# A change to a kernel

A Trainium2 kernel in raw Bass. Each change is traced through the code before it is run; then its result is given, and at the end why.

## The inputs

From the reference program:

~~~python
D_MODEL = 1024
BATCH = 1
SEQ = 512
DEPTH = 2
GRID_W = 64
CTX_LEN = 256
N_EVEN = (DEPTH + 1) // 2
N_ODD = DEPTH // 2
RMS_EPS = 1e-6
POOL_WIDTH = D_MODEL // 2
POOL_WINDOWS = (2, 4, 8, 16)
POOL_GROUP = POOL_WIDTH // len(POOL_WINDOWS)
HG_WIDTH = D_MODEL // 2
HG_HEAD_DIM = 128
HG_HEADS = HG_WIDTH // HG_HEAD_DIM
HG_CHUNK = 64
AB_IN = POOL_WIDTH + 5 * HG_WIDTH
AB_MIX = POOL_WIDTH + HG_WIDTH
ATT_HEAD_DIM = 128
ATT_HEADS = D_MODEL // ATT_HEAD_DIM
ATT_KV_HEADS = 2
ATT_GROUP = ATT_HEADS // ATT_KV_HEADS
ATT_IN = (ATT_HEADS + 2 * ATT_KV_HEADS) * ATT_HEAD_DIM
Q_BLOCK = 128
ROPE_THETA = 10000.0
FFN_HIDDEN = ((8 * D_MODEL + 3 * 256 - 1) // (3 * 256)) * 256
F32 = jnp.float32
N_A_LAYERS = DEPTH // 2
N_B_LAYERS = DEPTH - N_A_LAYERS
GATED_NORM_EPS = 1e-5
SSM_EXPAND = 2
SSM_D_INNER = SSM_EXPAND * D_MODEL
SSM_HEAD_DIM = 64
SSM_N_HEADS = SSM_D_INNER // SSM_HEAD_DIM
SSM_N_GROUPS = 8
SSM_D_STATE = 128
SSM_CONV = 4
SSM_CHUNK = 128
FFN_DIM = 2816
def setup_inputs(seed=0):
    out = dict(first_inputs(seed))
    for name, value in second_inputs(seed + 1).items():
        if name != "x":
            out[name + "_2"] = value
    return out
def setup_inputs(seed=0):
    import zlib
    import numpy as np
    out = dict(_drawn_inputs(seed))
    spreads = {}
    factors = {'norm_g': 2.796,
     'hg_lower': 8.0,
     'hg_onorm_g': 8.0,
     'att_qnorm_g': 8.0,
     'att_knorm_g': 8.0,
     'a_norm_2': 4.427,
     'ssm_conv_b_2': 4.906,
     'ssm_d_2': 200.0,
     'ssm_norm_2': 6.759,
     'kv_norm_2': 8.0,
     'b_norm_2': 8.0,
     'ffn_norm_2': 6.104}
    for name, (base, spread) in spreads.items():
        noise = np.random.default_rng([zlib.crc32(name.encode()), seed]).standard_normal(out[name].shape)
        drawn = base * np.exp(spread * noise) if base else spread * noise
        out[name] = __import__('jax').numpy.asarray(drawn.astype(out[name].dtype))
    for name, factor in factors.items():
        out[name] = (out[name] * factor).astype(out[name].dtype)
    return out
~~~

## The kernel

This version passes the check below. Parts that the changes do not touch are left out, as marked.

~~~python
import numpy as np
import concourse.bass as bass
from concourse import mybir
from contextlib import ExitStack
P = 128
D = 1024
ND = D // P
TL, TC = 512, 256
TA = TL + TC
HID = 2816
NH = HID // P
EPS = 1e-6
GEPS = 1e-5
RAW, SPL = 4, 2
KC = 11
NBANK = 4
CH = 128
NCH = TA // CH
HEADS = 4
LEVELS = (1, 2, 4, 8, 16, 32, 64)
DI = 2048
NG = 8
NSH = 32
SCALE = float(P) ** -0.5
# ... lines 25 to 42 left out
def upto(taken, n, seed=0):
    return taken[0], taken[1] + n + seed
# ... lines 45 to 47 left out
    def take(self, name, n):
        if name not in self.sems:
            self.sems[name], self.at[name] = self.make(name), 0
        base = self.at[name]
        self.at[name] += n
        return self.sems[name], base
def build(nc, xT, ctxT, cvec, vecs, cst, ada0n, ada0, ada1, w_ab_in, w_ab_out, w_pool, w_f0u, w_f0d, w_att_in, w_att_out,
# ... lines 55 to 58 left out
    with ctx:
# ... lines 60 to 69 left out
        K = 1024
# ... lines 71 to 82 left out
        ones = seq("ones", [P, P])
        ident = seq("ident", [P, P])
# ... lines 85 to 94 left out
        ps = [two[i // 2][:, 512 * (i % 2):512 * (i % 2) + 512] for i in range(8)]
# ... lines 96 to 101 left out
        def arena(name, shape, off, dt=f32):
            t = at(name, shape, A0 + off, dt)
            assert made[name][1] <= A0 + ARENA, name
            return t
# ... lines 106 to 115 left out
        cnt = Counts(lambda n: ctx.enter_context(nc.semaphore(n)))
# ... lines 117 to 120 left out
        mm_free = cnt.take("mm_free", 0)[0]
# ... lines 122 to 148 left out
            def dve(self, dve): pass
            def pe(self, pe): pass
# ... lines 151 to 156 left out
        third = (arena("third_hi", [P, 8, P], 132 * K, f32r), arena("third_lo", [P, 8, P], 136 * K, f32r))
# ... lines 158 to 161 left out
        class Side:
            def sp(self, sp, i, j): pass
            def act_first(self, act): pass
            def dve_first(self, dve): pass
# ... lines 166 to 176 stand in the diff
                self.side, self.gate_ctx, self.early, self.free_k = side or Side(), gate_ctx, early, free_k
                self.spl = 2 * SPL if hi_act else SPL
# ... lines 179 to 198 left out
            def sp(self, sp):
                def turn(i, a):
                    for j in range(RAW):
# ... lines 202 to 204 left out
                        sp.dma_start(w_raw[j][:, 0:self.kt], src).then_inc(raw_ready[j], 16)
# ... lines 206 to 245 left out
            def pe(self, pe):
# ... lines 247 to 281 left out
                def turn(i, a):
# ... lines 283 to 290 left out
                    for n in range(SPL if head else 0, self.per):
                        bank = self.bank(n)
                        pe.wait_ge(mm_free, self.tile0 + self.per * i + n + 1 + NBANK - self.per)
                        if isinstance(i, int) and i == 0 and n == 0 and self.first_after:
                            pe.wait_ge(mm_free, self.tile0 + 1 + NBANK - self.per + self.first_after)
                        both = self.ctx_rhs is not None and self.per * a + n >= self.ctx_from
                        first_tile = self.early is not None and not head and isinstance(i, int) and i == 0 and n == 0
                        for part in range(self.parts):
                            j = n * self.parts + part
                            s = j % self.spl
                            w_h, w_l = self.split(i, j)
# ... lines 302 to 309 stand in the diff
                                    if first_tile:
                                        pe.wait_ge(*self.early.tile_ready(k))
                                    nc.tensor.matmul(dst, w_h[:, k], hi, start=kk == 0, stop=False)
                                    nc.tensor.matmul(dst, w_h[:, k], lo, start=False, stop=False)
                                    last = nc.tensor.matmul(dst, w_l[:, k], hi, start=False,
                                                            stop=kk == self.parts * self.kt - 1)
                                    if self.free_k and isinstance(i, int) and self.per * i + n == self.tiles - 1 and k < self.kt - 1:
# ... lines 317 to 322 stand in the diff
            def act(self, act):
# ... lines 324 to 328 left out
            def round_hi(self, act, i, j):
# ... lines 330 to 332 left out
                nc.scalar.copy(s_hi[j % self.spl][:, 0:self.kt], w_raw[j][:, 0:self.kt]).then_inc(hi_done, 1)
# ... lines 334 to 337 left out
            def dve(self, dve):
                self.side.dve_first(dve)
                if self.evac_dve:
                    self.loops(dve, lambda i, a: self.evac_dve(self, dve, i, a))
                elif self.rows:
                    self.loops(dve, lambda i, a: self.rows.dve(dve, i, a))
            def tile(self, i, n):
                return SPL + self.chunk0 + RAW * i + (n + 1) * self.parts
            def bank(self, n):
                return n % NBANK if self.per == NBANK else n % 2
# ... lines 348 to 353 stand in the diff
                return (mm_free, NBANK + self.tile0 + self.tiles)
        class OutGemm(Phase):
            def __init__(self, w, parts, kt, rhs, tail, gate=None, k_gate=None, bank_gate=None, banks=(4, 5, 7, 0), t=TL,
                         ctx_rhs=None, ctx_banks=(), side=None, hi_act=False, bank_gate_at=3, led=0, after=None, third=None, third_free=None):
# ... lines 358 to 369 left out
            def place(self, c):
                g, r = divmod(c, 4 * self.parts)
                part, t = divmod(r, 4)
# ... lines 373 to 380 left out
            def ctx_out(self, t):
                return ps[self.ctx_banks[t % len(self.ctx_banks)]][:, 0:TC]
# ... lines 383 to 480 left out
            def dve(self, dve):
                for t in range(ND):
                    self.tail.dve(self, dve, t)
                    self.side.dve(dve, t, 0)
                self.tail.dve_end(dve)
# ... lines 486 to 500 left out
            def dve(self, dve, t):
                j = t - 1
                if 1 <= j:
                    dve.wait_ge(*upto(self.sq_ready, j + 1))
                    so_far = self.buf(0) if self.so_far is None else self.so_far
                    sig(nc.vector, nc.vector.tensor_tensor(self.buf(0) if j == ND - 2 else so_far, so_far, self.buf(j), ALU.add), self.sq_added)
            def pe(self, pe, t):
                out_ = ps[self.bank][:, 0:self.n]
                if t == ND - 2:
                    pe.wait_ge(*upto(self.sq_added, ND - 2))
                    nc.tensor.matmul(out_, ones[:], self.buf(0), start=True, stop=False)
                if t == ND - 1:
                    pe.wait_ge(*upto(self.sq_ready, ND))
                    nc.tensor.matmul(out_, ones[:], self.buf(t), start=False, stop=True).then_inc(self.sq_summed[0], 1)
# ... lines 515 to 519 left out
            def dve(self, g, dve, t):
                self.sum.dve(dve, t)
                dve.wait_ge(*g.tile_done(t))
                nc.vector.tensor_tensor(x[:, t], x[:, t], g.out(t), ALU.add).then_inc(mm_free, 1)
# ... lines 524 to 528 left out
            def pe(self, pe, t):
                self.sum.pe(pe, t)
# ... lines 531 to 564 left out
            def pe(self, pe, t):
                if t < ND - 1:
                    self.sum.pe(pe, t)
# ... lines 568 to 649 left out
            def pe(self, pe, t):
                self.sum.pe(pe, t)
# ... lines 652 to 756 left out
            def dve(self, g, dve, t):
                if t == ND - 1:
                    self.csum.dve(dve, t)
                super().dve(g, dve, t)
                if t < ND - 1:
                    self.csum.dve(dve, t)
            def pe(self, pe, t):
                self.sum.pe(pe, t)
                if t < ND - 1:
                    self.csum.pe(pe, t)
# ... lines 767 to 781 left out
            def dve(self, g, dve, t):
                self.sum.dve(dve, t)
            def pe(self, pe, t):
                self.sum.pe(pe, t)
# ... lines 786 to 812 left out
            def pe(self, pe):
                for k in range(self.nt):
                    pe.wait_ge(self.sq_ready[0], self.sq_ready[1] + k + 1)
                    nc.tensor.matmul(ps[6][:, 0:self.t], ones[:], self.bufs[k % 2][:, 0:self.t], start=k == 0,
                                     stop=k == self.nt - 1).then_inc(self.sq_summed[0], 1)
# ... lines 818 to 854 left out
            def ready(self, k):
                return (self.added[0], self.added[1] + k + 1)
# ... lines 857 to 890 left out
            def dve(self, dve):
                dve.wait_ge(*upto(self.c_ready, 1))
# ... lines 893 to 912 left out
            def dve(self, dve, i, a, part=0, parts=1):
                if a < self.until:
                    for q in range(part * self.per // parts, (part + 1) * self.per // parts):
                        self.rows.chunk(dve, self.first + self.per * i + q, (self.rows.m0 + self.first) // 2 + (self.per // 2) * i + q // 2, q % 2)
# ... lines 917 to 998 left out
            def pe(self, pe, t, q):
                if t == 1:
                    pe.wait_ge(*upto(self.sq, 1))
                    for k in range(ND):
                        last = nc.tensor.matmul(ps[1][:, 0:TC], ones[:], ch_sq[:, k], start=k == 0, stop=k == ND - 1)
                    last.then_inc(self.sum[0], 1)
# ... lines 1005 to 1066 left out
            def pe(self, pe, i, n):
                if (i, n) == (7, 1):
                    pe.wait_ge(*upto(self.folded, ND))
                    nc.tensor.matmul(ps[6][:], ones[:], self.acc, start=True, stop=True).then_inc(self.sum[0], 1)
# ... lines 1071 to 1107 left out
            def pe(self, pe, i, n):
                if (i, n) == (0, 2):
                    pe.wait_ge(*upto(self.sq, 1))
                    for k in range(ND):
                        last = nc.tensor.matmul(ps[6][:, 0:TC], ones[:], ch_sq[:, k], start=k == 0, stop=k == ND - 1)
                    last.then_inc(self.sum[0], 1)
# ... lines 1114 to 1212 left out
        f_ready = cnt.take("hg_f", 2 * HEADS)
        def z_evac_act(g, act, i, a):
            funcs = {0: [ACT.Copy] * 4, 1: [ACT.Silu] * 4}.get(a, [ACT.Silu, ACT.Sigmoid, ACT.Sigmoid, ACT.Copy])
            if a == 4:
                act.wait_ge(ada_used, 4 + 2 * 32)
# ... lines 1218 to 1223 stand in the diff
                nc.scalar.activation(dst[:, CTX], g.ctx_out(n), funcs[n]).then_inc(mm_free, 1)
                if a >= 2 and n >= 2:
# ... lines 1226 to 1228 left out
                    act.wait_ge(mm_free, NBANK + g.tile0 + 4 * i + n)
                    nc.scalar.activation(f, f, ACT.Identity, scale=omlv[:, d:d + 1], bias=lbv[:, d:d + 1]).then_inc(f_ready[0], 1)
# ... lines 1231 to 1244 left out
            def dve(self, dve):
                sig(nc.vector, nc.vector.tensor_tensor(small[:, 24:32], V("hg_lower", 0, 8), V("hg_lower", 8, 8), ALU.subtract), self.diff)
                dve.wait_ge(self.lb[0], self.lb[1] + 1)
                vstep(nc.vector.tensor_scalar(omlv, lbv, -1.0, 1.0, ALU.mult, ALU.add))
# ... lines 1249 to 1251 left out
        class Windows:
# ... lines 1253 to 1255 left out
            def dve(self, g, dve, turn):
                if turn == 0:
                    dve.wait_ge(phase_in, self.edges)
                    dve.wait_ge(mm_free, NBANK + g.tile0 + 4)
# ... lines 1260 to 1262 left out
                for w in (2 * turn, 2 * turn + 1):
                    u, half = z[:, w], 1 << w
                    nc.vector.tensor_copy(p_buf[2][:, 8:8 + TC], u[:, CTX])
                    vstep(nc.vector.tensor_copy(p_buf[2][:, 16 + TC:16 + TC + TL], u[:, LAT]))
                    src = 2
                    for j in range(w + 1):
                        step, dst = 1 << j, j % 2
                        n = PW - 2 * step + 1
                        vstep(nc.vector.tensor_tensor(p_buf[dst][:, 0:n], p_buf[src][:, 0:n], p_buf[src][:, step:step + n], ALU.add))
                        src = dst
                    s_ctx, s_lat = p_buf[src][:, 8 - half:8 - half + TC], p_buf[src][:, 16 + TC - half:16 + TC - half + TL]
                    for e, v in enumerate((s_ctx[:, 0:8], s_ctx[:, TC - 8:TC], s_lat[:, 0:8], s_lat[:, TL - 8:TL])):
                        last = nc.vector.tensor_tensor(v, v, p_edge[:, w, 8 * e:8 * e + 8], ALU.mult)
# ... lines 1276 to 1294 stand in the diff
                self.gate, self.windows, self.val = gate, windows, loaded(1)
# ... lines 1296 to 1302 stand in the diff
                self.rstd, self.o_read, self.gated = cnt.take("hg_rstd", n), cnt.take("hg_o_read", n), cnt.take("hg_gated", n)
# ... lines 1304 to 1307 left out
                for h in range(n + 1):
                    t = h - 1
# ... lines 1310 to 1315 stand in the diff
                    if t >= 0:
# ... lines 1317 to 1346 left out
            def chunks(self, *use):
                return self.slot(*use)[:, 0:TA].rearrange("p (c t) -> p c t", c=NCH)
            def ready(self, *use):
                return upto(self.in_ps, self.signalled.index(use) + 1)
            def freed(self, what, h, i=0):
# ... lines 1352 to 1365 left out
                return upto(self.pool_lo, self.pool_at.index(h) + 1)
# ... lines 1367 to 1406 stand in the diff
                def tail_kv(t, d):
# ... lines 1408 to 1411 left out
                    last.then_inc(self.in_ps[0], 1)
                def tail_o(t, part):
                    if part == 0:
                        open_slot("o", t)
                        pe.wait_ge(*upto(self.masked, 5 * t + 5))
                        pe.wait_ge(*upto(self.blocks, 2 * t + 2))
# ... lines 1418 to 1424 left out
                    if part:
                        last.then_inc(self.o_ready[0], 1)
                def tail_pool(g):
# ... lines 1428 to 1430 left out
                    pe.wait_ge(*upto(self.windows.ready, 4))
                    nc.tensor.matmul(dst[:, 0:512], p_w[:, g], z[:, g, 0:512], start=True, stop=True)
                    nc.tensor.matmul(dst[:, 512:TA], p_w[:, g], z[:, g, 512:TA], start=True, stop=True).then_inc(self.in_ps[0], 1)
                def tail_sum(t):
                    open_slot("sum", t)
                    dst, sq = self.slot("sum", t), z[:, 10 + 4 * t]
# ... lines 1437 to 1457 stand in the diff
                    else:
# ... lines 1459 to 1485 left out
                pe.wait_ge(*self.freed("sum", HEADS - 1))
            def keys(self, act, h):
                for d in range(2):
                    if h >= 2:
# ... lines 1490 to 1505 stand in the diff
                nc.scalar.preload_act_table_set(LN_EXP)
# ... lines 1507 to 1512 stand in the diff
                            if t >= 1:
# ... lines 1514 to 1523 stand in the diff
                    if h + 1 < HEADS:
                        self.keys(act, h + 1)
# ... lines 1526 to 1571 stand in the diff
                    nc.vector.tensor_tensor(ho, ho, z[:, 4 + t], ALU.mult).then_inc(self.gated[0], 1)
                def rest(t):
                    dve.wait_ge(*upto(self.mix_hi, t + 1))
                    nc.vector.tensor_tensor(mix_lo[4 + t][:], z[:, 11 + 4 * t], mix_hi[4 + t][:].bitcast(f32), ALU.subtract).then_inc(self.mix_lo[0], 1)
                def mask(h, l):
                    dve.wait_ge(*self.ready("level", h, l))
                    dve.wait_ge(*(upto(self.masked, 5 * h + l) if l else upto(self.diag, h + 1)))
                    m = hmask[:, l:l + 1].bitcast(mybir.dt.uint32).to_broadcast([P, NCH, P])
                    nc.vector.copy_predicated(hg_a[h % 2][:, :, :], m, self.chunks("level", h, l)).then_inc(self.masked[0], 1)
                def pool_lo(g):
                    dve.wait_ge(*upto(self.pool_hi, self.pool_at.index(g) + 1))
                    nc.vector.scalar_tensor_tensor(mix_lo[g][:], self.slot("pool", g)[:, 0:TA], V("pool_scale", g),
                                                   mix_hi[g][:].bitcast(f32), ALU.mult, ALU.subtract).then_inc(self.pool_lo[0], 1)
                def chain(t):
                    for d in range(2):
                        dve.wait_ge(*self.ready("kv", t, d))
                    dve.wait_ge(*upto(self.tree, 7 * t + 7))
                    if t >= 1:
                        dve.wait_ge(*upto(self.o_ready, t))
                    for i in range(NCH - 1):
                        for d in range(2):
# ... lines 1593 to 1596 left out
                            else:
                                last = nc.vector.tensor_copy(h_st[d][0][:], kv)
# ... lines 1599 to 1613 stand in the diff
                            rest(t - 1)
                        step(h, 1)
# ... lines 1616 to 1629 left out
                        step(h, 5)
                    if t >= 0:
# ... lines 1632 to 1640 stand in the diff
                rest(HEADS - 1)
            def prod(self, h, l, flat=False):
                n = TA >> l
                v = hg_t[:, :, TA - 2 * n:TA - n] if l else z[:, 9 + 4 * h:11 + 4 * h]
                return v if flat else v.rearrange("p d (n s) -> p d n s", s=2)
        def y_evac(dst, cdst=None):
            def act(g, act, i, a):
                for n in range(g.per):
# ... lines 1649 to 1654 left out
                    ins.then_inc(mm_free, 1)
# ... lines 1656 to 1756 left out
            def dve(self, dve):
                n = len(self.side.heads)
                self.heads(dve, 2, n - 1)
                self.q_rest(dve, 0)
                self.k_rest(dve, 0)
                self.scale(dve, n - 1)
# ... lines 1763 to 1866 left out
            def dve(self, dve, i, n):
                if (i, n) != (2, 3):
                    return
                for k in range(ND):
                    dve.wait_ge(*upto(self.hi, k + 1))
                    nc.vector.tensor_tensor(h_lo[:, k], ps[4 + k % 2][:], h_hi[:, k].bitcast(f32), ALU.subtract).then_inc(self.lo[0], 1)
# ... lines 1873 to 1880 left out
            def pe(self, pe):
                if not self.inside:
                    self.turn(pe)
# ... lines 1884 to 2005 left out
                        nc.vector.tensor_tensor(self.heads[h]["lo"], ps[6 + h % 2][:], self.heads[h]["hi"].bitcast(f32), ALU.subtract).then_inc(self.lo[0], 1)
# ... lines 2007 to 2822 left out
            def pe(self, pe):
                pe.sem_inc(chunk_done, SPL)
                pe.wait_ge(dve_step, 1)
                pe.wait_ge(const_in, 32)
# ... lines 2827 to 2830 left out
            def dve(self, dve):
                dve.wait_ge(*self.rms.done)
                for k in range(ND):
                    sig(nc.vector, nc.vector.scalar_tensor_tensor(y[:, k], x[:, k], V("final_norm", k), rstd[:], ALU.mult, ALU.mult), self.scaled)
# ... lines 2835 to 2857 left out
        AdaC(ada_bufs0, None)
# ... lines 2859 to 2866 stand in the diff
        gm = OutGemm(w_ab_out, 1, 8, lambda k: (mix_hi[k][:, LAT], mix_lo[k][:, LAT]), tail, ctx_rhs=lambda k: (mix_hi[k][:, CTX], mix_lo[k][:, CTX]),
                     k_gate=lambda k: upto(hg.pool_lo, 4) if k < 4 else upto(hg.mix_lo, k - 3), banks=(0, 1, 4), ctx_banks=(2, 3, 5), led=2, third=third, third_free=upto(hg.o_ready, HEADS - 1))
        hg.product = gm
# ... lines 2870 to 2872 left out
        def ffn_add(up, down, ap, evac, tail, early=None, first_after=0):
            g = Gemm(up, 2 * NH, 1, 8, hrhs, evac_act=evac.act, evac_dve=evac.dve, gate_k=ap and ap.tile_ready, table=ACT.Silu, early=early,
                     own=(third, fourth, fifth) if ap else (), own_after=ap and ap.total_begun, first_after=first_after)
# ... lines 2876 to 2879 left out
        gu = Gemm(w_f0u, 2 * NH, 1, 8, hrhs, evac_act=sw.act, evac_dve=sw.dve, gate_k=tail.tile_ready, table=ACT.Silu, side=rows1, peel=tuple(range(1, 11)),
                  own=(third, fourth0, fifth), own_after=tail.total_begun)
# ... lines 2882 to 2912 left out
        at_ = at1 = Attention([dict(q=(q_hi[h], z1_lo[:, h, 0:TL]), k=(k_hi[h // 4], z1_lo[:, 8 + h // 4]),
                              values=[v1[:, (h // 4) * 6 + c] for c in range(6)],
                              hi=o1_hi[h][:], lo=o1_lo[h][:]) for h in range(8)], rp, tk)
# ... lines 2916 to 2928 left out
        def conv_ffn(layer, up, down, before, r, first_after=0):
# ... lines 2930 to 2940 left out
        at_ = tk.attention = Dilated(gm, tk, ng.last_read)
        r = AddGainTail(vgain("ffn_norm", 8))
        gm = product(r, OutGemm(w_o, 1, 8, lambda k: (o2_hi[k][:], o2_lo[k][:]), r, k_gate=lambda k: upto(at_.lo, k + 1), banks=(0, 4, 5, 7), led=2))
        at_.out = gm
# ... lines 2945 to 2947 left out
        block = ctx.enter_context(nc.Block())
# ... lines 2949 to 3009 left out
    def chunks(w, kt, order=None):
        k, f = w.shape
        v = w.reshape(k // (kt * P), kt, P, f // P, P).transpose(3, 0, 2, 1, 4)
        if order is not None:
            v = v[order]
        return np.ascontiguousarray(v.reshape(-1, P, kt, P))
# ... lines 3016 to 3070 left out
~~~

## The check

Each version is built for the chip and then run in the instruction-level simulator with its race detector on. The run must end, and the outputs must be finite and agree with the reference within bounds. A version can fail by a data race, a semaphore race, a deadlock, NaN or inf, wrong values, a read of memory that it has not written, or a refusal by the build. The simulator fills memory that was never written with NaN and refuses most reads of bytes that still belong to an earlier tile.

## Change 1, to the kernel above

~~~diff
--- before.py
+++ after.py
@@ -166,11 +166,13 @@
             def act(self, act, i, q): pass
             def dve(self, dve, i, q): pass
             def pe(self, pe, i, n): pass
+            def pe_between(self, pe, i, n, part, k): pass
         class Gemm(Phase):
             def __init__(self, w, tiles, parts, kt, rhs, t=TL, ctx_rhs=None, ctx_from=0, evac_act=None, evac_dve=None,
                          peel=(), gate=None, gate_k=None, gate_c=None, rows=None, table=None, hi_act=False, side=None, gate_ctx=None,
-                         early=None, free_k=None, third=None, first_after=0, own=(), own_after=None):
+                         early=None, free_k=None, third=None, first_after=0, own=(), own_after=None, ctx_pairs=False):
                 super().__init__()
+                self.ctx_pairs = ctx_pairs
                 self.own, self.own_after = own, own_after
                 self.third, self.first_after, self.quad = third, first_after, len(own) == RAW - SPL + 1
                 self.seam_peel = tuple(sorted({1, 2, *peel})) if self.quad else None
@@ -302,8 +304,8 @@
                             pe.wait_ge(split_done, RAW + self.chunk0 + RAW * i + j + 1)
                             if both and self.gate_ctx:
                                 pe.wait_ge(*self.gate_ctx)
-                            for rhs, dst in ((self.rhs, ps[bank][:, 0:self.t]),) + (
-                                    ((self.ctx_rhs, self.ctx_out(n)),) if both else ()):
+                            for half, (rhs, dst) in enumerate(((self.rhs, ps[bank][:, 0:self.t]),) + (
+                                    ((self.ctx_rhs, self.ctx_out(n)),) if both else ())):
                                 for k in range(self.kt):
                                     kk = part * self.kt + k
                                     hi, lo = rhs(kk)
@@ -317,6 +319,8 @@
                                         last.then_inc(self.free_k, 1)
                                     if first_tile and k == 3:
                                         self.early.sum_last(pe)
+                                    if k < self.kt - 1:
+                                        self.side.pe_between(pe, i, n, half, k)
                             last.then_inc(chunk_done, 1)
                         self.side.pe(pe, i, n)
                 self.loops(pe, turn, self.seam_peel if self.quad else self.pe_peel)
@@ -348,6 +352,8 @@
             def out(self, n):
                 return ps[self.bank(n)][:, 0:self.t]
             def ctx_out(self, n):
+                if self.ctx_pairs:
+                    return ps[4 + n % 2][:, TC * (n // 2):TC * (n // 2) + TC]
                 return ps[4 + n][:, 0:TC]
             @property
             def all_read(self):
@@ -1218,6 +1224,8 @@
             if a == 4:
                 hg.keys(act, 0)
             for n in range(4):
+                if a == 5:
+                    hg.first_head(act, n)
                 act.wait_ge(chunk_done, g.tile(i, n))
                 dst = z[:, 4 * i + n]
                 nc.scalar.activation(dst[:, LAT], g.out(n), funcs[n])
@@ -1276,19 +1284,32 @@
                     vstep(last)
                     nc.vector.scalar_tensor_tensor(u[:, CTX], s_ctx, 0.5 / half, u[:, CTX], ALU.mult, ALU.subtract)
                     sig(nc.vector, nc.vector.scalar_tensor_tensor(u[:, LAT], s_lat, 0.5 / half, u[:, LAT], ALU.mult, ALU.subtract), self.ready)
-        hg_q = [[arena(f"hg_q{b}{d}", [P, TA], (6 * b + 3 * d if b else 132 + 3 * d) * K) for d in range(2)] for b in range(2)]
-        hg_k = [[arena(f"hg_k{b}{d}", [P, TA], (12 + 6 * b + 3 * d if b else 138 + 3 * d) * K) for d in range(2)] for b in range(2)]
-        hg_t = arena("hg_t", [P, 2, TA], 24 * K)
-        hg_a = [arena(f"hg_a{b}", [P, NCH, P], (30 + 3 * b) * K) for b in range(2)]
+        hg_qq = [arena(f"hg_qq{b}", [P, 2, TA], (6 if b else 132) * K) for b in range(2)]
+        hg_kk = [arena(f"hg_kk{b}", [P, 2, TA], (18 if b else 138) * K) for b in range(2)]
+        hg_q = [[hg_qq[b][:, 1 - d] for d in range(2)] for b in range(2)]
+        hg_k = [[hg_kk[b][:, d] for d in range(2)] for b in range(2)]
+        hg_kc = [arena(f"hg_kc{i}", [P, TA], 3 * i * K) for i in range(2)]
+        hg_t = arena("hg_t", [P, 2, TA], 120 * K)
+        hg_a = [arena(f"hg_a{b}", [P, NCH, P], 33 * K if b else 126 * K + 512) for b in range(2)]
         v_tok = [arena(f"v_tok{b}", [P, NCH, P], (36 + 3 * b) * K) for b in range(2)]
         k_tok = [arena(f"k_tok{d}", [P, NCH, P], (42 + 3 * d) * K) for d in range(2)]
-        h_st = [[arena(f"h_st{d}{i}", [P, P], 120 * K + 512 * (5 * d + i)) for i in range(NCH - 1)] for d in range(2)]
-        p_w = arena("p_w", [P, 4, P], 125 * K)
+        h_st = [[arena(f"h_st{d}{i}", [P, P], 12 * K + 512 * (5 * d + i)) for i in range(NCH - 1)] for d in range(2)]
+        p_w = arena("p_w", [P, 4, P], 30 * K)
         t_end = lambda b, d: small[:, 32 + 12 * b + 6 * d:38 + 12 * b + 6 * d]
         t_ends = lambda b: small[:, 32 + 12 * b:44 + 12 * b].rearrange("p (d c) -> p d c", d=2)
         mix_hi = [arena(f"mix_hi{k}", [P, TA], (48 + 3 * (k if k < 4 else 8 + 4 * (k - 4))) * K, f32r) for k in range(8)]
         mix_lo = [arena(f"mix_lo{k}", [P, TA], (48 + 3 * (4 + k if k < 3 else 10 if k == 3 else 9 + 4 * (k - 4))) * K, f32r) for k in range(8)]
         TAIL_POOL = {2: (0,), 3: (1,), 4: (2, 3)}
+        def both(v, half, n):
+            return bass.AP(v.tensor, v.offset, [list(v.ap[0]), [2 * half, n // (2 * half)], [TA + half, 2], [1, half]])
+        class FirstHead(Side):
+            def pe(self, pe, i, n):
+                if isinstance(i, int) and (i, n) == (5, 0):
+                    hg.diagonal(pe, 0)
+            def pe_between(self, pe, i, n, part, k):
+                at_ = ((1, 0, 6), (1, 1, 5), (2, 0, 2), (2, 0, 6), (2, 1, 4), (3, 0, 1), (3, 0, 6))
+                if isinstance(i, int) and i == 5 and (n, part, k) in at_:
+                    hg.level(pe, 0, at_.index((n, part, k)))
         class Hgrn(Phase):
             def __init__(self, gate, windows):
                 super().__init__()
@@ -1296,7 +1317,8 @@
                 n = HEADS
                 self.k_ready, self.q_ready = cnt.take("hg_k_ready", 2 * n), cnt.take("hg_q_ready", 2 * n)
                 self.tree = cnt.take("hg_tree", 7 * n)
-                self.stepped, self.half_in = cnt.take("hg_stepped", 14 * n), cnt.take("hg_half_read", 7 * n)
+                self.q_stepped, self.k_stepped = cnt.take("hg_stepped", 7 * n), cnt.take("hg_half_read", 7 * n)
+                self.kc = cnt.take("hg_kc", 7 * n)
                 self.diag, self.masked, self.blocks = cnt.take("hg_diag", n), cnt.take("hg_masked", 5 * n), cnt.take("hg_blocks", 2 * n)
                 self.v_read, self.k_read, self.chained = cnt.take("hg_v_read", n), cnt.take("hg_k_read", 2 * n), cnt.take("hg_chained", n)
                 self.o_ready, self.o_sq, self.sum_read = cnt.take("hg_o_ready", n), cnt.take("hg_o_sq", n), cnt.take("hg_sum_read", n)
@@ -1310,6 +1332,12 @@
                     def use(slot, *what):
                         self.place[what] = slot
                         self.uses.append(what)
+                    if h == 0:
+                        use(3, "diag", h)
+                        for l in range(7):
+                            use(3, "level", h, l)
+                        use(2, "v", h)
+                        continue
                     if h < n:
                         use(2, "diag", h)
                         use(7 * h % 2, "level", h, 0)
@@ -1367,40 +1395,46 @@
             def order(self, d):
                 return [1, 0, 5, 4, 3, 2] if d else list(range(NCH))
             def sp(self, sp):
-                sp.wait_ge(*upto(self.windows.ready, 4))
+                sp.wait_ge(*self.gate)
                 sp.dma_start(p_w[:, :, :], w_pool).then_inc(phase_in, 16)
+            def keys_of(self, h, l):
+                if h == 0:
+                    return z[:, 8 if l == 0 or l % 2 else 9]
+                return hg_kc[(7 * h + l) % 2][:, :]
+            def open_slot(self, pe, *use):
+                at_ = self.uses.index(use)
+                before = [u for u in self.uses[:at_] if self.place[u] == self.place[use]]
+                if before:
+                    pe.wait_ge(*self.freed(*before[-1]))
+                return self.chunks(*use)
+            def diagonal(self, pe, h):
+                dst, q = self.open_slot(pe, "diag", h), z[:, 8 + 4 * h]
+                pe.wait_ge(*upto(self.k_ready, 2 * h + 2))
+                for c in range(NCH):
+                    for d in range(2):
+                        last = nc.tensor.matmul(dst[:, c], hg_k[h % 2][d][:, c * CH:(c + 1) * CH], q[:, c * CH:(c + 1) * CH], start=d == 0, stop=d == 1)
+                last.then_inc(self.in_ps[0], 1)
+            def level(self, pe, h, l):
+                half, b = LEVELS[l], h % 2
+                dst = self.open_slot(pe, "level", h, l)
+                if l:
+                    pe.wait_ge(*upto(self.q_stepped, 7 * h + l))
+                else:
+                    pe.wait_ge(*upto(self.q_ready, 2 * h + 2))
+                pe.wait_ge(*upto(self.kc, 7 * h + l + 1))
+                for c in range(NCH):
+                    last = nc.tensor.matmul(dst[:, c], self.keys_of(h, l)[:, c * CH:(c + 1) * CH], both(hg_qq[b][:, 0, c * CH:(c + 1) * CH], half, CH), start=True, stop=True)
+                last.then_inc(self.in_ps[0], 1)
             def pe(self, pe):
-                pe.wait_ge(self.gate[0], self.gate[1] - 2)
-                def open_slot(*use):
-                    at_ = self.uses.index(use)
-                    before = [u for u in self.uses[:at_] if self.place[u] == self.place[use]]
-                    if before:
-                        pe.wait_ge(*self.freed(*before[-1]))
-                    return self.chunks(*use)
-                def level(h, l):
-                    half, b = LEVELS[l], h % 2
-                    dst = open_slot("level", h, l)
-                    for d in range(2):
-                        if l:
-                            pe.wait_ge(*upto(self.stepped, 14 * h + 2 * l + d - 1))
-                        else:
-                            pe.wait_ge(*upto(self.k_ready, 2 * h + d + 1))
-                            pe.wait_ge(*upto(self.q_ready, 2 * h + d + 1))
-                        for c in range(NCH):
-                            k, q = hg_k[b][d][:, c * CH:(c + 1) * CH], hg_q[b][d][:, c * CH:(c + 1) * CH]
-                            if d == 0:
-                                last = nc.tensor.matmul(dst[:, c], k, q, start=True, stop=True)
-                            else:
-                                first = lambda a: a.rearrange("p (n s t) -> p n s t", s=2, t=half)[:, :, 0]
-                                last = nc.tensor.matmul(first(dst[:, c]), k, first(q), start=True, stop=True)
-                        last.then_inc(self.in_ps[0] if d else self.half_in[0], 1)
+                open_slot = lambda *use: self.open_slot(pe, *use)
+                level = lambda h, l: self.level(pe, h, l)
                 def turned(dst, src, n):
                     for c in range(n):
                         last = nc.tensor.transpose(dst[:, c], src[:, c * CH:(c + 1) * CH], ident[:])
                     last.then_inc(self.in_ps[0], 1)
                 def tail_k(t, d):
                     dst = open_slot("k", t, d)
-                    pe.wait_ge(*upto(self.stepped, 14 * t + 13 + d))
+                    pe.wait_ge(*upto(self.k_stepped, 7 * t + 7))
                     for i, c in enumerate(self.order(d)[:-1]):
                         last = nc.tensor.transpose(dst[:, i], hg_k[t % 2][d][:, c * CH:(c + 1) * CH], ident[:])
                     last.then_inc(self.in_ps[0], 1)
@@ -1437,21 +1471,16 @@
                     pe.wait_ge(*upto(self.o_sq, t + 1))
                     nc.tensor.matmul(dst[:, 0:512], ones[:], sq[:, 0:512], start=True, stop=True)
                     nc.tensor.matmul(dst[:, 512:TA], ones[:], sq[:, 512:TA], start=True, stop=True).then_inc(self.in_ps[0], 1)
-                for h in range(HEADS + 1):
+                pe.wait_ge(*self.gate)
+                turned(open_slot("v", 0), z[:, 11], NCH)
+                for h in range(1, HEADS + 1):
                     t = h - 1
                     if h < HEADS:
-                        dst, q = open_slot("diag", h), z[:, 8 + 4 * h]
-                        pe.wait_ge(*upto(self.k_ready, 2 * h + 2))
-                        for c in range(NCH):
-                            for d in range(2):
-                                last = nc.tensor.matmul(dst[:, c], hg_k[h % 2][d][:, c * CH:(c + 1) * CH], q[:, c * CH:(c + 1) * CH], start=d == 0, stop=d == 1)
-                        last.then_inc(self.in_ps[0], 1)
+                        self.diagonal(pe, h)
                         level(h, 0)
                     if t >= 0:
                         tail_k(t, 0)
                         tail_k(t, 1)
-                    if h == 0:
-                        pe.wait_ge(*self.gate)
                     if h < HEADS:
                         level(h, 1)
                         turned(open_slot("v", h), z[:, 11 + 4 * h], NCH)
@@ -1490,16 +1519,47 @@
                         act.wait_ge(*upto(self.k_read, 2 * (h - 2) + 2))
                     act.wait_ge(*upto(f_ready, 2 * h + d + 1))
                     nc.scalar.activation(hg_k[h % 2][d][:], z[:, 9 + 4 * h + d], ACT.Identity, scale=-1.0, bias=ones[:, 0:1]).then_inc(self.k_ready[0], 1)
+            def joined(self, act, h, l):
+                if h == 0 and l == 0:
+                    act.wait_ge(*self.ready("diag", 0))
+                if h == 0 and l == 1:
+                    act.wait_ge(*self.ready("level", 0, 0))
+                if 7 * h + l >= 3:
+                    act.wait_ge(*self.ready("level", (7 * h + l - 2) // 7, (7 * h + l - 2) % 7))
+                if l:
+                    act.wait_ge(*upto(self.k_stepped, 7 * h + l))
+                    src, scale, bias = both(hg_kk[h % 2][:, 0], LEVELS[l], TA), 1.0, 0.0
+                else:
+                    src, scale, bias = both(z[:, 9 + 4 * h], 1, TA), -1.0, ones[:, 0:1]
+                dst = self.keys_of(h, l).rearrange("p (n s t) -> p n s t", s=2, t=LEVELS[l])
+                nc.scalar.activation(dst, src, ACT.Identity, scale=scale, bias=bias).then_inc(self.kc[0], 1)
+            def diagonal_out(self, act, h):
+                act.wait_ge(*self.ready("diag", h))
+                nc.scalar.copy(hg_a[h % 2][:, :, :], self.chunks("diag", h)).then_inc(self.diag[0], 1)
+            def block(self, act, h, l):
+                half, src = LEVELS[l], self.chunks("level", h, l)
+                act.wait_ge(*self.ready("level", h, l))
+                act.wait_ge(*upto(self.masked, 5 * h + 5))
+                for n in range(CH // (2 * half)):
+                    lo, hi = slice(2 * half * n, 2 * half * n + half), slice(2 * half * n + half, 2 * half * n + 2 * half)
+                    nc.scalar.copy(hg_a[h % 2][lo, :, hi], src[lo, :, hi])
+                    last = nc.scalar.copy(hg_a[h % 2][hi, :, lo], src[hi, :, lo])
+                last.then_inc(self.blocks[0], 1)
+            def first_head(self, act, n):
+                if n == 1:
+                    self.joined(act, 0, 0)
+                    act.wait_ge(*upto(self.windows.ready, 4))
+                    self.diagonal_out(act, 0)
+                    self.joined(act, 0, 1)
+                if n == 2:
+                    for l in range(2, 6):
+                        self.joined(act, 0, l)
+                if n == 3:
+                    self.joined(act, 0, 6)
+                    self.block(act, 0, 5)
+                    self.block(act, 0, 6)
             def act(self, act):
-                def block(h, l):
-                    half, src = LEVELS[l], self.chunks("level", h, l)
-                    act.wait_ge(*self.ready("level", h, l))
-                    act.wait_ge(*upto(self.masked, 5 * h + 5))
-                    for n in range(CH // (2 * half)):
-                        lo, hi = slice(2 * half * n, 2 * half * n + half), slice(2 * half * n + half, 2 * half * n + 2 * half)
-                        nc.scalar.copy(hg_a[h % 2][lo, :, hi], src[lo, :, hi])
-                        last = nc.scalar.copy(hg_a[h % 2][hi, :, lo], src[hi, :, lo])
-                    last.then_inc(self.blocks[0], 1)
+                block = lambda h, l: self.block(act, h, l)
                 def pool_hi(g):
                     act.wait_ge(*self.ready("pool", g))
                     nc.scalar.activation(mix_hi[g][:], self.slot("pool", g)[:, 0:TA], ACT.Copy, scale=V("pool_scale", g)).then_inc(self.pool_hi[0], 1)
@@ -1507,6 +1567,9 @@
                 act.wait_ge(*self.gate)
                 for h in range(HEADS + 1):
                     t = h - 1
+                    if 0 < h < HEADS:
+                        self.diagonal_out(act, h)
+                        self.joined(act, h, 1)
                     if t >= 0:
                         for d in range(2):
                             act.wait_ge(*self.ready("k", t, d))
@@ -1514,10 +1577,14 @@
                                 act.wait_ge(*upto(self.chained, t))
                             nc.scalar.copy(k_tok[d][:, 0:NCH - 1], self.chunks("k", t, d)[:, 0:NCH - 1]).then_inc(self.k_read[0], 1)
                     if h < HEADS:
+                        if h:
+                            self.joined(act, h, 2)
                         act.wait_ge(*self.ready("v", h))
                         if h >= 2:
                             act.wait_ge(*upto(self.o_ready, h - 1))
                         nc.scalar.copy(v_tok[h % 2][:, :, :], self.chunks("v", h)).then_inc(self.v_read[0], 1)
+                        if h:
+                            self.joined(act, h, 3)
                     else:
                         for g in TAIL_POOL[h]:
                             pool_hi(g)
@@ -1526,46 +1593,65 @@
                     if h < HEADS:
                         for g in TAIL_POOL.get(h, ()):
                             pool_hi(g)
+                        if h:
+                            self.joined(act, h, 4)
+                    sq = z[:, 10 + 4 * t]
                     if t >= 0:
-                        sq = z[:, 10 + 4 * t]
                         act.wait_ge(*upto(self.o_ready, t + 1))
                         sig(nc.scalar, nc.scalar.activation(sq, self.slot("o", t)[:, 0:TA], ACT.Square), self.o_sq)
+                    if 0 < h < HEADS:
+                        self.joined(act, h, 5)
+                    if t >= 0:
                         act.wait_ge(*self.ready("sum", t))
                         sig(nc.scalar, nc.scalar.activation(sq, self.slot("sum", t)[:, 0:TA], ACT.Ln, scale=1.0 / P, bias=epsv[:, 0:1]), self.sum_read)
                         nc.scalar.activation(sq, sq, ACT.Exp, scale=-0.5).then_inc(self.rstd[0], 1)
                     if h < HEADS:
-                        block(h, 5)
-                        block(h, 6)
+                        if h:
+                            self.joined(act, h, 6)
+                        if h + 1 < HEADS:
+                            self.joined(act, h + 1, 0)
+                        if h:
+                            block(h, 5)
+                            block(h, 6)
                     if t >= 0:
                         act.wait_ge(*upto(self.gated, t + 1))
                         nc.scalar.copy(mix_hi[4 + t][:], z[:, 11 + 4 * t]).then_inc(self.mix_hi[0], 1)
+            def queries(self, dve, h):
+                for d in range(2):
+                    if h >= 2:
+                        dve.wait_ge(*upto(self.o_ready, h - 1))
+                    dve.wait_ge(*upto(f_ready, 2 * h + d + 1))
+                    nc.vector.tensor_tensor(hg_q[h % 2][d][:], z[:, 8 + 4 * h], z[:, 9 + 4 * h + d], ALU.mult).then_inc(self.q_ready[0], 1)
             def dve(self, dve):
+                queries = lambda h: self.queries(dve, h)
+                def views(x_, l):
+                    return x_.rearrange("p (n s t) -> p n s t", s=2, t=LEVELS[l])
+                def keys(h, l):
+                    n = TA // (2 * LEVELS[l])
+                    t = self.prod(h, l)
+                    if l:
+                        dve.wait_ge(*upto(self.tree, 7 * h + l))
+                    else:
+                        dve.wait_ge(*upto(self.k_ready, 2 * h + 2))
+                        dve.wait_ge(*self.ready("diag", h))
+                    dve.wait_ge(*upto(self.kc, 7 * h + l + 1))
+                    for d in range(2):
+                        k = views(hg_k[h % 2][d], l)[:, :, d]
+                        last = nc.vector.tensor_tensor(k, k, t[:, d, :, 1 - d:2 - d].to_broadcast([P, n, LEVELS[l]]), ALU.mult)
+                    last.then_inc(self.k_stepped[0], 1)
+                    nxt = t_ends(h % 2) if l == 6 else self.prod(h, l + 1, flat=True)
+                    nc.vector.tensor_tensor(nxt, t[:, :, :, 0], t[:, :, :, 1], ALU.mult).then_inc(self.tree[0], 1)
                 def step(h, l):
-                    half, b = LEVELS[l], h % 2
-                    n = TA // (2 * half)
+                    n = TA // (2 * LEVELS[l])
+                    t = self.prod(h, l)
+                    keys(h, l)
+                    if l == 0:
+                        dve.wait_ge(*upto(self.q_ready, 2 * h + 2))
+                    dve.wait_ge(*self.ready("level", h, l))
                     for d in range(2):
-                        t = self.prod(h, l)[:, d]
-                        q, k = (x_[:, :].rearrange("p (n s t) -> p n s t", s=2, t=half) for x_ in (hg_q[b][d], hg_k[b][d]))
-                        qs, ks = (0, 1) if d else (1, 0)
-                        if l:
-                            dve.wait_ge(*upto(self.tree, 7 * h + l))
-                        else:
-                            dve.wait_ge(*upto(self.k_ready, 2 * h + d + 1))
-                            dve.wait_ge(*upto(self.q_ready, 2 * h + d + 1))
-                            dve.wait_ge(*self.ready("diag", h))
-                        dve.wait_ge(*(self.ready("level", h, l) if d else upto(self.half_in, 7 * h + l + 1)))
-                        nc.vector.tensor_tensor(q[:, :, qs], q[:, :, qs], t[:, :, ks:ks + 1].to_broadcast([P, n, half]), ALU.mult)
-                        nc.vector.tensor_tensor(k[:, :, ks], k[:, :, ks], t[:, :, qs:qs + 1].to_broadcast([P, n, half]), ALU.mult).then_inc(self.stepped[0], 1)
-                        if d == 0:
-                            t = self.prod(h, l)
-                            nxt = t_ends(h % 2) if l == 6 else self.prod(h, l + 1, flat=True)
-                            nc.vector.tensor_tensor(nxt, t[:, :, :, 0], t[:, :, :, 1], ALU.mult).then_inc(self.tree[0], 1)
-                def queries(h):
-                    for d in range(2):
-                        if h >= 2:
-                            dve.wait_ge(*upto(self.o_ready, h - 1))
-                        dve.wait_ge(*upto(f_ready, 2 * h + d + 1))
-                        nc.vector.tensor_tensor(hg_q[h % 2][d][:], z[:, 8 + 4 * h], z[:, 9 + 4 * h + d], ALU.mult).then_inc(self.q_ready[0], 1)
+                        q = views(hg_q[h % 2][d], l)[:, :, 1 - d]
+                        last = nc.vector.tensor_tensor(q, q, t[:, d, :, d:d + 1].to_broadcast([P, n, LEVELS[l]]), ALU.mult)
+                    last.then_inc(self.q_stepped[0], 1)
                 def gated(t):
                     dve.wait_ge(*upto(self.o_read, t + 1))
                     ho = z[:, 11 + 4 * t]
@@ -1599,15 +1685,10 @@
                         if i < NCH - 2:
                             vstep(last)
                     sig(nc.vector, last, self.chained)
-                queries(0)
-                dve.wait_ge(*self.gate)
                 dve.wait_ge(phase_in, self.windows.edges)
                 for h in range(HEADS + 1):
                     t = h - 1
                     if h < HEADS:
-                        dve.wait_ge(*self.ready("diag", h))
-                        nc.vector.tensor_tensor(hg_a[h % 2][:, :, :], self.chunks("diag", h), ident[:, :].unsqueeze(1).to_broadcast([P, NCH, P]),
-                                                ALU.mult).then_inc(self.diag[0], 1)
                         step(h, 0)
                         mask(h, 0)
                         if t >= 1:
@@ -1632,9 +1713,12 @@
                         dve.wait_ge(*upto(self.rstd, t + 1))
                         ho = z[:, 11 + 4 * t]
                         nc.vector.scalar_tensor_tensor(ho, self.slot("o", t)[:, 0:TA], V("onorm"), z[:, 10 + 4 * t], ALU.mult, ALU.mult).then_inc(self.o_read[0], 1)
+                    if h == 0:
+                        step(h, 6)
+                        dve.wait_ge(*self.gate)
                     if h + 1 < HEADS:
                         queries(h + 1)
-                    if h < HEADS:
+                    if 0 < h < HEADS:
                         step(h, 6)
                     if t >= 0:
                         gated(t)
@@ -2859,8 +2943,15 @@
         hp = HgPrep()
         wins = Windows(hp.val)
         turns0 = AdaTurns(rows0, 0, 8, 4)
+        def first_mixer_dve(g, dve, i, a):
+            if a < 4:
+                turns0.dve(dve, i, a)
+            else:
+                wins.dve(g, dve, a - 4)
+            if a == 4:
+                hg.queries(dve, 0)
         gm = Gemm(w_ab_in, 24, 1, 8, hrhs, ctx_rhs=crhs, evac_act=z_evac_act, peel=(1, 2, 3, 4, 5), gate_k=ap.tile_ready, gate_c=apc.tile_ready, rows=turns0, third=third,
-                  evac_dve=lambda g, dve, i, a: turns0.dve(dve, i, a) if a < 4 else wins.dve(g, dve, a - 4))
+                  evac_dve=first_mixer_dve, side=FirstHead(), ctx_pairs=True)
         AdaEnd(0, 16, 48, (1, 2, 3), (ada_used, 4 + 2 * 32))
         hg = Hgrn(gm.all_read, wins)
         tail = BothSeamTail(gain(0, 1), gain(0, 2), shift(0, 1))
~~~

### Trace

1. Hunks, in order.
 - `Side.pe_between` and the Gemm flag `ctx_pairs`.
 - The `half` loop calls `pe_between` after every k below kt-1.
 - `ctx_out`: `ps[4 + n]` becomes `ps[4 + n % 2]`, columns `TC*(n//2)`.
 - `z_evac_act` calls `hg.first_head` at a == 5.
 - Arena moves: hg_qq, hg_kk, hg_kc, hg_t, hg_a, h_st, p_w. `both` is a hand-built AP, and `FirstHead` is new.
 - Semaphores: `stepped` and `half_in` become `q_stepped`, `k_stepped` and `kc`.
 - Head 0 uses slot 3 for diag and all levels, slot 2 for v.
 - p_w's DMA waits on the gate. PE diagonal and level become methods; a level is one matmul per chunk.
 - ACT gains `joined`, `diagonal_out` and `first_head`. DVE steps are split into keys and queries.
 - `queries(0)` moves into the Gemm's turn 4, and step (0,6) precedes the gate.

2. Arena. hg_kc 0–6K, hg_qq[1] 6–12K, h_st 12–17K, hg_kk[1] 18–24K, p_w 30–32K, hg_a[1] 33–36K, v_tok 36–42K, k_tok 42–48K, hg_t 120–126K, hg_a[0] 126.5–129.5K, hg_qq[0] 132–138K, hg_kk[0] 138–144K. No two of these overlap. `third` (132–140K) overlaps head 0's buffers, as it did before. The first query write waits on `f_ready`, which follows the evacuation of turn 2, after the phase's first chunks. Earlier tenants of 0–6K and 120–130K are in left-out lines.

3. `both(v, half, n)`: steps [2·half], [TA+half, 2], [1, half]. s=0 gives the first half of row r, s=1 the second half of row r+1. hg_kk row d holds direction d, and its keys are on half d; hg_qq row 1-d holds direction d, and its queries are on half 1-d. For half=64 and n=128 this is one block, ending at TA+127 within the two rows. All later steps stay in one partition, inside the tensor, as the Trainium skill's SBUF page requires.

4. Is hg_a still right without the identity product? `diagonal_out` copies the full 128×128 blocks. Levels 0–4 by `mask` and 5–6 by `block` overwrite every off-diagonal position, and `block` waits `masked` 5h+5. The values hold.

5. Could turn 5 deadlock? PE diagonal runs after tile (5,0) and needs k_ready 2, from `hg.keys(act, 0)` at a == 4. Level 0 inside tile (5,1) needs diag 1, q_ready 2 and kc 1. ACT supplies kc and diag before it waits for tile (5,1), and windows.ready 4 comes from DVE turns 4 and 5. Level 1 at (1,1,5) needs masked 1, q_stepped 1 and kc 2, which DVE's step (0,0) and mask and ACT's joined(0,1) produce. The last levels, 5 and 6, sit in tile (5,3) and are fed by ACT's n == 3 work before that tile's evacuation. Step (0,6) stands before DVE's gate. No cycle appears in these lines. Whether `AdaEnd`, built between the two phases, makes DVE wait on later PE work is in left-out lines and cannot be settled.

6. PSUM pairs. Tile n=0's context is bank 4, columns 0:256; n=2's is bank 4, columns 256:512; n=1 and n=3 share bank 5. Does PE's write of n=2 follow ACT's read of n=0? The wait is
 `pe.wait_ge(mm_free, self.tile0 + self.per * i + n + 1 + NBANK - self.per)`.
 With per=4 and NBANK=4 this is tile0+4i+n+1. `all_read` is NBANK+tile0+tiles, so tile j has been read at NBANK+tile0+j+1. Tile j therefore waits for tile j-4 only. In turn 0, n=2 asks tile0+3, which is already met at phase start.
 In turn 1, tile 6 waits for tile 2's read, while ACT may still be reading tile 4's context half in bank 4. Likewise tile 8 (n=0) waits for tile 4, while tile 6's half may still be being read.

7. Does something else order it? PE's other printed wait there is `split_done`; ACT's rounding belongs to `hi_act`, which this Gemm leaves False. `pe_between` does nothing for i below 5. In turn 5 it does help: level 0 inside tile (5,1) waits kc 1, incremented after ACT issued tile (5,0)'s reads, and level 2 at (2,0,2) waits kc 3, behind n=1's. Turns 0–4 have no such wait. The Trainium skill's PSUM page says a TensorE write and a ScalarE read collide on bank × quadrant even at disjoint columns, and that the guard must be by bank. ACT normally finishes well before the second tile's context half, so the overlap is possible, not certain in time. Lines 283–290 at the head of the turn are left out; a wait there could not stand between the tiles of one turn.

8. z[8] for head 0. `keys_of(0, 0)` is `z[:, 8]`, so `joined(act, 0, 0)` now overwrites head 0's query row. Its readers are PE's diagonal and DVE's
 `nc.vector.tensor_tensor(hg_q[h % 2][d][:], z[:, 8 + 4 * h], z[:, 9 + 4 * h + d], ALU.mult)`.
 The write waits only
 `if h == 0 and l == 0: act.wait_ge(*self.ready("diag", 0))`.
 That covers PE. Does it cover DVE? The diagonal waits `k_ready`, which ACT increments; `q_ready` is first awaited by PE in level 0, after the write, because level 0 first needs diag 1, which ACT signals behind `joined(act, 0, 0)`. The `windows.ready` 4 wait stands after `joined(act, 0, 0)` in `first_head`.
 ACT's wait at a == 4 on `ada_used` concerns row work of turns a < 4, ahead of `hg.queries` in DVE order. DVE at turn 4 runs `wins.dve` first and the queries after it, and nothing it signals there reaches ACT before the write.
 So DVE's two reads of z[8] and ACT's write of z[8] are unordered. If DVE is late, the queries are products of joined keys.

9. Later `joined` calls. joined(0,1) rewrites z[8] after ready level (0,0). joined(0,2) writes z[9] after `k_stepped` 2, which follows DVE's reads of z[9..10] in step (0,0). joined(0,3) waits level (0,1). These close, as do DVE's key updates against ACT's reads, through `kc` 7h+l+1.

10. Operands and the DMA. Copies and activations read PSUM or SBUF and write SBUF in fp32, legal for ScalarE. p_w's new wait on the gate is later than the windows wait it replaces.

11. Weighing. Two orders are missing: the shared context banks 4 and 5 in turns 0–4, met first, and the overwrite of z[8] against `queries(0)` in turn 5. Both are accesses to one memory with no semaphore path, whichever engine happens to be quicker. Values would probably come out right at normal timing, so a detector of unordered accesses is what should stop this version. The forecast is a data race.

Verdict before the run: it fails with a data race (chance of passing: 22 in 100).

### Result

The version failed with a data race.

~~~text
PsumBankConflict: PSUM bank conflict (core 0): Activation READ(two2) and the earlier PE WRITE(two2) both use PSUM bank 4, partitions 0-31, and nothing orders them: the earlier instruction is PE instruction #180 and engine Activation is only synchronized with PE instructions through #143.
Prior Instruction I-11106 :  PE Matmult out=[dt.float32@two2_set+256:[[1024, 128], [1, 256]]] in=[dt.float32r@c_hi_81_set+768:[[2048, 128], [1, 256]], dt.float32r@third_hi_87_set+384:[[1024, 128], [1, 128]]] start_tensor_calc=False stop_tensor_calc=False tile_size=(128, 128) tile_position=(0, 0) 
Current Instruction I-3438 : ACT Activation out=[dt.float32@z_137_set:[[18432, 128], [1, 256]]] in=[dt.float32@two2_set:[[1024, 128], [1, 256]], 0, 1, 0] func=ActivationFunctionType.Copy  update:S[mm_free]++1
~~~

## Trying a fix

Steps 6 and 7 found it: PE #180 writes tile (0,2)'s context half, `two2` +256, while ACT reads tile (0,0)'s half, both bank 4. The context write needs tile j-2's read first. Step 8's overwrite of `z[:, 8]` needs `q_ready` 2 as well.

~~~diff
--- before.py
+++ after.py
@@ -307,4 +307,6 @@
                             for half, (rhs, dst) in enumerate(((self.rhs, ps[bank][:, 0:self.t]),) + (
                                     ((self.ctx_rhs, self.ctx_out(n)),) if both else ())):
+                                if half and self.ctx_pairs:
+                                    pe.wait_ge(mm_free, self.tile0 + self.per * i + n - 1 + NBANK)
                                 for k in range(self.kt):
                                     kk = part * self.kt + k
@@ -1523,4 +1525,5 @@
                 if h == 0 and l == 0:
                     act.wait_ge(*self.ready("diag", 0))
+                    act.wait_ge(*upto(self.q_ready, 2))
                 if h == 0 and l == 1:
                     act.wait_ge(*self.ready("level", 0, 0))
~~~

Count NBANK + tile0 + j - 1 is reached by tile j-2's context read, so banks 4 and 5 are free in every turn. In turn 5 ACT evacuates tiles (5,0) and (5,1) before PE needs those counts, and the queries depend only on `f_ready`, so neither wait closes a cycle. The remaining risk is a fault that stood behind the first: the left-out `freed` and `AdaEnd` lines, or an earlier tenant of a moved arena range. Chance of passing: 66 in 100.

The patched version passed the check.

The run confirms that the patched version passes in the simulator; it was not run on a chip. The bank wait cures the reported fault and gives up overlap of a context half with the read of tile j-2. The wait on `q_ready` was not tested alone, so the z[8] fault is not proven by a run. The forecast's "the queries depend only on `f_ready`" is false: at turn 4 `wins.dve` runs first, with its own waits.

## Why change 1 failed

A wait made for one buffer distance does not guard a second buffer with a shorter one. The latent banks return after four tiles, and the wait at tile0+4i+n+1 fits them; under `ctx_pairs` a context bank returns after two. Before the change `ps[4 + n]` gave each tile of a turn its own context bank, so the lag of four covered both.

On a chip (not run) the overlap harms: the Trainium skill's PSUM page says a TensorE write and a ScalarE read on one bank and quadrant raise `PSUM_COLLISION` even at disjoint columns, and the reader mostly gets wrong data.

The trace in hindsight. Steps 6 and 7 decided it, and the run stopped at their pair in turn 0.

Step 5 has level 5 fed by ACT's n == 3 work, but its `kc` 6 comes from `joined(act, 0, 5)` in the n == 2 loop `for l in range(2, 6)`; the verdict does not rest on it. Step 7's "ACT normally finishes well before the second tile's context half" did not hold in this run, where PE's write for n=2 at k=3 came earlier than ACT's read of n=0. Step 7's last sentence is too strong: `range(SPL if head else 0, self.per)` leaves tiles 0 and 1 of a head turn to left-out lines, so a wait there could stand before n=2; the message shows that none orders the two accesses. Step 11's limit to turns 0–4 is too narrow: tile (5,0)'s context half waits only for tile (4,0)'s read, and no printed wait orders it after the read of tile (4,2), which shares bank 4.

Step 8's second fault, ACT's write of z[8] against DVE's query reads, is not in the message. The patched version closes it with `act.wait_ge(*upto(self.q_ready, 2))` before the write. Steps 2 and 5 left earlier tenants and `AdaEnd` to unseen lines. The patched version changes neither and meets no trouble from them in the simulator.

To carry over. When a change packs two tiles into one PSUM bank, recompute the reuse distance per bank and check that the writer's wait covers the nearest earlier tile in that bank, since disjoint columns of one bank and quadrant do not separate TensorE from ScalarE.
